# A change to a kernel

A Trainium2 kernel in raw Bass. Each change is traced through the code before it is run; then its result is given, and at the end why.

## The inputs

From the reference program:

~~~python
D_MODEL = 1024
BATCH = 1
SEQ = 2048
DEPTH = 2
A_EXPAND = 2
A_WIDTH = A_EXPAND * D_MODEL
A_GROUPS = 8
A_GROUP_DIM = A_WIDTH // A_GROUPS
CHUNK = 128
HEAD_DIM = 64
Q_HEADS = D_MODEL // HEAD_DIM
KV_HEADS = 2
Q_PER_KV = Q_HEADS // KV_HEADS
WINDOW = 128
ROPE_THETA = 10000.0
EPS = 1e-6
kernel_name = "yoco_gmlp_swa_sink_hybrid"
_drawn_inputs = setup_inputs
def setup_inputs(seed: int = 0) -> dict:
    key = jax.random.key(seed)
    ks = jax.random.split(key, 24)
    na = DEPTH // 2
    nb = DEPTH - na
    D = D_MODEL
    f32 = jnp.float32
    nrm = lambda k, shape, s: jax.random.normal(k, shape, f32) * s
    x = nrm(ks[0], (BATCH, SEQ, D), 1.0)
    c = nrm(ks[1], (BATCH, D), 1.0)
    positions = jnp.broadcast_to(jnp.arange(SEQ, dtype=jnp.int32)[None, :], (BATCH, SEQ))
    return {
        "x": x,
        "c": c,
        "positions": positions,
        "a_norm": 1.0 + nrm(ks[2], (na, D), 0.02),
        "a_ada_w": nrm(ks[3], (na, D, 3 * D), 0.5 * D ** -0.5),
        "a_ada_b": nrm(ks[4], (na, 3 * D), 0.01),
        "a_w_in": nrm(ks[5], (na, D, 3 * A_WIDTH), D ** -0.5),
        "a_ln_g": 1.0 + nrm(ks[6], (na, A_WIDTH), 0.02),
        "a_ln_b": nrm(ks[7], (na, A_WIDTH), 0.02),
        "a_w_s": nrm(ks[8], (na, A_GROUPS, CHUNK, CHUNK), CHUNK ** -0.5),
        "a_b_s": 1.0 + nrm(ks[9], (na, A_GROUPS, CHUNK), 0.02),
        "a_w_out": nrm(ks[10], (na, A_WIDTH, D), A_WIDTH ** -0.5),
        "kv_norm": 1.0 + nrm(ks[11], (D,), 0.02),
        "w_kv": nrm(ks[12], (D, 2 * KV_HEADS * HEAD_DIM), D ** -0.5),
        "b_norm": 1.0 + nrm(ks[13], (nb, D), 0.02),
        "b_ada_w": nrm(ks[14], (nb, D, 3 * D), 0.5 * D ** -0.5),
        "b_ada_b": nrm(ks[15], (nb, 3 * D), 0.01),
        "b_w_in": nrm(ks[16], (nb, D, 2 * Q_HEADS * HEAD_DIM), D ** -0.5),
        "b_sinks": nrm(ks[17], (nb, Q_HEADS), 0.5),
        "b_w_out": nrm(ks[18], (nb, Q_HEADS * HEAD_DIM, D), (Q_HEADS * HEAD_DIM) ** -0.5),
        "final_norm": 1.0 + nrm(ks[19], (D,), 0.02),
    }
def setup_inputs(seed=0):
    import zlib
    import numpy as np
    out = dict(_drawn_inputs(seed))
    spreads = {}
    factors = {'a_norm': 8.0,
     'a_ada_b': 8.0,
     'a_ln_g': 25.585,
     'a_ln_b': 24.779,
     'a_b_s': 8.0,
     'kv_norm': 25.763,
     'b_norm': 25.378,
     'b_ada_b': 8.0,
     'b_sinks': 64.0,
     'final_norm': 7.924}
    for name, (base, spread) in spreads.items():
        noise = np.random.default_rng([zlib.crc32(name.encode()), seed]).standard_normal(out[name].shape)
        drawn = base * np.exp(spread * noise) if base else spread * noise
        out[name] = __import__('jax').numpy.asarray(drawn.astype(out[name].dtype))
    for name, factor in factors.items():
        out[name] = (out[name] * factor).astype(out[name].dtype)
    return out
~~~

## The kernel

This version passes the check below. Parts that the changes do not touch are left out, as marked.

~~~python
import concourse.bass as bass
from concourse import mybir
from contextlib import ExitStack
F32 = mybir.dt.float32
F32R = mybir.dt.float32r
I32 = mybir.dt.int32
U32 = mybir.dt.uint32
ALU = mybir.AluOpType
ACT = mybir.ActivationFunctionType
AXIS_X = mybir.AxisListType.X
P = 128
D = 1024
SEQ = 2048
WIDTH = 2 * D
KT = D // P
T = 512
NG = SEQ // T
NC = T // P
GROUPS = 8
# ... lines 20 to 34 left out
U_V, U_UZ, U_AO, A_UNITS = 0, 8, 24, 32
FIRST_B = A_UNITS * NG
# ... lines 37 to 40 left out
        for kind in "qz":
# ... lines 42 to 47 left out
        for kind in "qz":
# ... lines 49 to 57 left out
    for ku in range(2):
# ... lines 59 to 61 left out
B_UNITS, B_STARTS = b_order()
B_AT = {unit: ub for ub, unit in enumerate(B_UNITS)}
UNITS = FIRST_B + len(B_UNITS)
# ... lines 65 to 68 left out
    slots, first = [], 0
# ... lines 70 to 73 left out
        first = edge
# ... lines 75 to 79 left out
def unit_of(pc):
    return B_UNITS[pc // 8] + (pc % 8,) if 0 <= pc < B_PIECES else (None, 0, 0, 0, 0)
def by_halves(u):
    if u < FIRST_B:
        return u % 2 == 0 and u % A_UNITS != U_AO + 6
    kind, g, n, ku = B_UNITS[u - FIRST_B]
    return kind == "kv" or ku == 0 or (kind == "b" and n == 1 and g < NG - 1)
def freed(u, hh):
# ... lines 88 to 101 stand in the diff
    found = []
    for last in (pc - 1, pc):
        kind, g, n, ku, k = unit_of(last)
        if kind == "z" and ku == 1 and k % 2 == 1 and (k == 7) == (last == pc):
            found.append((g, n, k))
    return found
def keys_in(s):
    for g in range(NG):
        ready = 8 * B_AT[("kv", g, 0, 0)] + 9
# ... lines 111 to 120 left out
def yoco_kernel(nc, x, c, positions, a_norm, a_ada_w, a_ada_b, a_w_in, a_ln_g, a_ln_b, a_w_s, a_b_s,
# ... lines 122 to 124 left out
    with ctx:
# ... lines 126 to 129 left out
        K = 1024
        def region(size):
            at = here[0]
            here[0] += size
            return at
        def place(name, at, shape, dt):
            return nc.alloc_sbuf_tensor_at(name, [P] + shape, dt, offset=at)
        raw_at, whi_at = region(16 * K), region(16 * K)
        h_at, y_at, v_at = region(32 * K), region(32 * K), region(32 * K)
        x_at, x1_at, gt, sp_at = region(16 * K), region(16 * K), region(16 * K), region(12 * K)
        ga_at = region(4 * K)
        raw = [place(f"w_raw{p}", raw_at + 8 * K * p, [4, 512], F32) for p in range(2)]
        whi = [place(f"w_hi{p}", whi_at + 8 * K * p, [4, 512], F32R) for p in range(2)]
        wlo = [place(f"w_lo{p}", raw_at + 8 * K * p, [4, 512], F32R) for p in range(2)]
        def as_kv(w):
            return w[:].rearrange("p a (b n) -> p (a b) n", b=2)
# ... lines 146 to 176 left out
        kw = place("kw", sp_at + 4 * K, [T], F32)
        kvf = place("kvf", sp_at + 6 * K, [5, 2 * P], F32)
        df = place("df", sp_at + 11 * K, [NC, HEAD], F32)
        obt = place("obt", v_at + 28 * K + 512, [2, P], F32)
        gb_at = region(4 * K)
        gate_a = place("gate_a", ga_at, [D], F32)
        gate_b = place("gate_b", gb_at, [D], F32)
        wh = [place(f"wh{n}", w_at, [T], F32) for n, w_at in enumerate((x_at + 12 * K, x_at + 14 * K,
# ... lines 185 to 196 stand in the diff
        junk = place("junk", region(4 * K), [D], F32)
        ident = place("ident", region(512), [P], F32)
        ones = place("ones", region(512), [P], F32)
        keep = place("keep", region(512), [P], F32)
        prev = place("prev", region(512), [P], F32)
        bias0 = place("bias0", region(512), [P], F32)
        vec = place("vec", region(ROWS * 4), [ROWS], F32)
        stats = place("stats", region(NC * 4 * 6 * 4), [NC, 4, 6], F32)
        small_at = region(SMALL)
# ... lines 206 to 222 left out
        rden = place("rden", region(32), [2, 4], F32)
# ... lines 224 to 230 left out
        tables = nc.dram_tensor("rope_tables", [NG, P, 2, T], F32).ap()
# ... lines 232 to 238 stand in the diff
            s = ctx.enter_context(nc.semaphore(name))
            per[name] = per_group
            return s
        def at(name, i, k):
            return per[name] * i + k
        raw_in = [sem(f"raw_in{q}") for q in range(4)]
# ... lines 245 to 248 left out
        x1_out = sem("x1_out", 64)
# ... lines 250 to 256 stand in the diff
        piece_done, kv_full = sem("piece_done"), sem("kv_full", 3)
        pe_pro, ada_mm = sem("pe_pro"), sem("ada_mm")
        xt_full = sem("xt_full", 8)
        mix_full = sem("mix_full", 16)
# ... lines 261 to 267 stand in the diff
        x1_sq, t1_hi, kv_copied = sem("x1_sq", 1), sem("t1_hi", 8), sem("kv_copied", 4)
        kv_hi_done, k_dup, q_hi = sem("kv_hi_done", 2), sem("k_dup", 2), sem("q_hi", 8)
# ... lines 270 to 279 stand in the diff
        vs_ready, z_used, mix_used, y_done, y_lo = (sem("vs_ready", 8), sem("z_used", 16), sem("mix_used", 16),
# ... lines 281 to 312 left out
        def final_chunk(pc):
            kind, g, n, ku, k = unit_of(pc)
            if kind != "b" or n != 1 or ku != 1:
                return None
            if by_halves(FIRST_B + pc // 8):
                return (g, k - 4) if k >= 4 else None
            return (g, k // 2) if k % 2 == 1 else None
        def keep_y(eng, g, cnk):
# ... lines 321 to 334 stand in the diff
                if n < U_UZ:
                    j, kt = n // 2, 4 * (n % 2) + 2 * hh
                    sp.dma_start(there, wa[:, kt:kt + 2, WIDTH + 512 * j:WIDTH + 512 * j + 512]) \
                        .then_inc(raw_in[2 * p + hh], 16)
                elif n < U_AO:
                    g, kt = (n - U_UZ) // 2, 4 * (n % 2) + 2 * hh
                    sp.dma_start(there[:, :, 0:GD], wa[:, kt:kt + 2, GD * g:GD * g + GD]) \
                        .then_inc(raw_in[2 * p + hh], 16)
                    sp.dma_start(there[:, :, GD:2 * GD], wa[:, kt:kt + 2, 2 * WIDTH + GD * g:2 * WIDTH + GD * g + GD]) \
                        .then_inc(raw_in[2 * p + hh], 16)
                else:
                    k, nn = (n - U_AO) // 2, n % 2
                    sp.dma_start(there, wo[:, 4 * k + 2 * hh:4 * k + 2 * hh + 2, 512 * nn:512 * nn + 512]) \
# ... lines 348 to 364 stand in the diff
                        sp.wait_ge(piece_done, pieces(u - 2, freed(u - 2, hh)))
                    if u < FIRST_B:
# ... lines 367 to 369 left out
            def load_x(n):
                if n >= 1:
                    sp.wait_ge(xt_full, at("xt_full", n - 1, 8))
                sp.dma_start(xs[:], x[0, T * n:T * n + T, :].rearrange("(c p) d -> p c d", p=P)).then_inc(x_in, 16)
            def ada_piece(piece, kts=range(KT)):
                w = (a_ada_w if piece < 3 else b_ada_w)[0]
                for kt in kts:
                    n = KT * piece + kt
                    if n >= 4:
                        sp.wait_ge(ada_used, n - 3)
                    sp.dma_start(adw[:, n % 4, :], w[P * kt:P * kt + P, D * (piece % 3):D * (piece % 3) + D]) \
                        .then_inc(ada_in[n % 4], 16)
            def keep_turned(i, kt):
                m, _ = stage_of(i, kt)
# ... lines 384 to 391 left out
            def load_xk(g, part):
                first, n = ((0, 4), (4, 2), (6, 2))[part]
# ... lines 394 to 406 stand in the diff
                    sp.dma_start(zo[n % 2][32 * q:32 * q + 32, :], tt[n % 2][o:o + 32, :]).then_inc(sw_in[n % 2], 16)
# ... lines 408 to 416 left out
            for i in range(NG):
# ... lines 418 to 422 left out
                for j in range(4):
# ... lines 424 to 426 left out
                    if i == 0:
# ... lines 428 to 448 stand in the diff
                            .then_inc(fn_in, 16)
                if i >= 1:
                    sp.wait_ge(t1_full, at("t1_full", i - 1, 8))
# ... lines 452 to 458 stand in the diff
                    unit(first + U_AO + n)
                    if i >= 1 and n == 3:
                        keep_turned(i - 1, GROUPS - 1)
# ... lines 462 to 472 left out
            for s, slot in enumerate(SLOTS):
# ... lines 474 to 486 left out
                for k, pc in enumerate(slot):
                    u = FIRST_B + pc // 8
                    for hh in range(2):
                        if freed(u, hh) == pc % 8 + 1 and u + 2 < UNITS:
                            sp.wait_ge(piece_done, pieces(u, freed(u, hh)))
                            b_half(u + 2, hh)
                    kind, ug, n, ku, q = unit_of(pc)
                    if kind == "z" and n == 1 and q == 7:
# ... lines 495 to 500 left out
                        if ku == 1 and ug < NG - 1:
                            sp.wait_ge(roped, at("roped", ug, 8))
                            sp.dma_start(cs[:], tables[ug + 1]).then_inc(cs_in, 16)
# ... lines 504 to 509 left out
                    kind, ug, n, ku, q = unit_of(pc - 1)
# ... lines 511 to 536 left out
        def _(pool):
# ... lines 538 to 560 left out
            g.tensor_scalar(fexp[:], fexp[:], -1.0 / 32, 0.0, ALU.mult, ALU.add)
# ... lines 562 to 564 left out
            g.tensor_tensor(freq[:], freq[:], sign[:], ALU.mult).then_inc(pool_pro, 1)
            def lo(u, halves=(0, 1)):
                p = u % 2
                for hh in halves:
                    rows_ = slice(2 * hh, 2 * hh + 2)
# ... lines 570 to 575 stand in the diff
                pool.drain()
                g.tensor_tensor(dst_, tmp, mhalf[:, 0:tmp.shape[1]], ALU.pow).then_inc(signal, 1)
# ... lines 578 to 585 left out
            lo(1)
            pool.drain()
            pool.wait_ge(ws_in, 16)
            g.affine_select(out=wsn[:], in_=wsn[:], compare_op=ALU.is_ge, fill=0.0, base=0,
                            pattern=[[0, GROUPS], [-1, P]], channel_multiplier=1).then_inc(pool_mask, 1)
            for i in range(NG):
                first = A_UNITS * i
                lo(first + 2)
                if i >= 1:
# ... lines 595 to 600 stand in the diff
                pool.drain()
                g.tensor_tensor(v_rs[:], v_tmp[:], mhalf[:], ALU.pow).then_inc(v_rstd, 1)
                for n in range(10, 32):
# ... lines 604 to 615 stand in the diff
                    pool.nop(nofuse=True)
# ... lines 617 to 624 stand in the diff
                    pool.wait_ge(ready, a + 1)
                    last = g.affine_select(out=pt[:, 2 + m].rearrange("p (h q) -> p h q", h=4),
# ... lines 627 to 629 left out
                last.then_inc(pt_masked, 1)
            def normalise(a):
                pool.wait_ge(r_ready, a + 1)
                p4 = pp[:, a % 2, :, 1:P + 1]
                g.tensor_tensor(p4, p4, rden[:, a % 2, :, None].broadcast_to([P, 4, P]), ALU.mult) \
                    .then_inc(p_norm, 1)
            def tasks(pc):
                cnk = final_chunk(pc - 2)
                if cnk is not None:
# ... lines 639 to 646 stand in the diff
                    mask(a - 1)
                if 0 <= a < ATT:
# ... lines 649 to 654 left out
        def _(act):
            s_ = nc.scalar
            load_rows(act, ROW_SOURCES[4:], rows_in[1])
            act.wait_ge(dve_pro, 1)
            s_.activation(sct[:], vec[:, ROW_C:ROW_C + KT], ACT.Tanh, scale=0.5).then_inc(act_pro, 1)
            def hi(u, halves=(0, 1)):
                p = u % 2
                for hh in halves:
# ... lines 663 to 668 stand in the diff
            def x_squares(n):
                for cnk in range(NC):
# ... lines 671 to 679 left out
            def h_round(n, kt):
                b = kt % 4 if n else 4 + kt % 4
# ... lines 682 to 689 stand in the diff
                    last = s_.activation(dst_, bank(b), ACT.Identity, bias=sa[:, kt:kt + 1], scale=ga[:, kt:kt + 1])
                last.then_inc(h_hi, 1)
# ... lines 692 to 699 stand in the diff
                s_.activation(xks[m][:, 0, :], bank(b), ACT.Copy, scale=vec[:, ROW_KVN + kt:ROW_KVN + kt + 1])
                s_.activation(hbs[m][:, 0, :], bank(b), ACT.Identity, bias=sb_[:, kt:kt + 1], scale=gb[:, kt:kt + 1]) \
                    .then_inc(t1_hi, 1)
            x_squares(0)
            hi(0)
            hi(1)
            act.dma_start(wsn[:], a_w_s.rearrange("o g t s -> t (o g) s")).then_inc(ws_in, 16)
            act.dma_start(bsh[:], a_b_s.rearrange("o g t -> o (g t)").broadcast_to([P, GROUPS * P])) \
                .then_inc(bs_in, 16)
            act.dma_start(gate_a[:], a_ada_b[:, 2 * D:3 * D].broadcast_to([P, D])).then_inc(bc_in, 16)
            act.dma_start(gate_b[:], b_ada_b[:, 2 * D:3 * D].broadcast_to([P, D])).then_inc(bc_in, 16)
            act.dma_start(sinks[:], b_sinks.broadcast_to([P, HEADS])).then_inc(bc_in, 16)
# ... lines 712 to 714 left out
            for i in range(NG):
                first = A_UNITS * i
                if i >= 1:
                    x1_squares(i - 1)
                for j in range(4):
                    hi(first + 2 * j + 2)
                    for cnk in range(NC):
                        act.wait_ge(piece_done, pieces(first + U_V + 2 * j + 1, 2 * cnk + 2))
                        dst_ = vy[:, 2048 * j:2048 * j + 2048].rearrange("p (g c n) -> p g c n", g=2, c=NC)
# ... lines 724 to 729 stand in the diff
                        .then_inc(pos_in, 16)
                def y_round(ku):
                    if ku == 0 and i == 0:
# ... lines 733 to 738 stand in the diff
                        act.wait_ge(y_done, at("y_done", i, 2 * ku + t // 2 + 1))
                        s_.activation(y_hl[ku % 2][:, t, 0, :], vy[:, T * (4 * ku + t):T * (4 * ku + t) + T],
                                      ACT.Copy).then_inc(y_hi, 1)
                for g in range(GROUPS):
                    if i >= 1 and g >= 1:
                        turned_round(i - 1, g - 1, 6 + (g - 1) % 2)
                    hi(first + U_UZ + 2 * g + 2)
                    if g == GROUPS - 1:
# ... lines 747 to 750 left out
                    for ft in range(2):
                        act.wait_ge(piece_done, pieces(first + U_UZ + 2 * g + 1, 2 * ft + 2))
                        s_.activation(gu[:, ft, :], bank(ft), ACT.Gelu_apprx_tanh).then_inc(u_gelu, 1)
                    for ft in range(2):
# ... lines 755 to 760 stand in the diff
                if i >= 1:
                    turned_round(i - 1, GROUPS - 1, 7)
                hi(first + U_AO + 2)
                hi(first + U_AO + 3)
                if i == 0:
                    for j in range(NG):
                        s_.activation(tabo[:, j], tabo[:, j], ACT.Sin).then_inc(sin_done, 1)
# ... lines 768 to 772 left out
                hi(first + U_AO + 5)
                y_round(3)
                hi(first + U_AO + 6)
                hi(first + U_AO + 7)
                if i < NG - 1:
                    for kt in range(KT):
                        h_round(i + 1, kt)
                        if kt == 3:
                            hi(first + A_UNITS, (0,))
# ... lines 782 to 789 stand in the diff
            def oz_round(a):
                g, hg = a // STEPS, a % STEPS // 4
                for m in range(2):
                    n = 2 * hg + m
                    act.wait_ge(o_done, a + 1)
                    if g < NG - 1:
# ... lines 796 to 799 left out
                        there = ozs[m]
                    else:
                        there = oz_tile(g, n)
# ... lines 803 to 806 left out
                    s_.activation(there[:, 0, :], zg[:, n, :], ACT.Copy).then_inc(oz_hi, 1)
                if g < NG - 1:
                    oz_pairs[0] += 1
            def tasks(pc):
                kind, g, n, ku, k = unit_of(pc)
                if kind == "kv" and k == 7:
                    if g >= 1:
                        act.wait_ge(vf_shifted, g)
                    for cnk in range(NC):
# ... lines 816 to 819 left out
                        s_.activation(kvf[:, cnk + 1, :], bank(cnk, 2 * P), ACT.Copy).then_inc(kv_copied, 1)
                if kind == "z" and ku == 1 and k % 2 == 1:
# ... lines 822 to 825 left out
                    s_.activation(zg[:, m, :], bank(m % 4), ACT.Tanh, scale=0.5).then_inc(zb_tanh, 1)
                kind2, g2, n2, ku2, k2 = unit_of(pc - 4)
                if kind2 == "q" and ku2 == 1 and k2 % 2 == 1:
# ... lines 829 to 831 left out
                        act.wait_ge(s_full, STEPS * (g2 - 1) + 4 * (m // 2) + 4)
# ... lines 833 to 840 stand in the diff
                    squares(xr_of(*cnk), ssq2[:, cnk[1]:cnk[1] + 1]).then_inc(x2_sq, 1)
                kt = turned_at(pc - 1)
                if kt is not None:
                    turned_round(NG - 1, kt, 4 + kt % 2)
            def kv_round(g, kh):
                rows_, cols_ = slice(64 * kh, 64 * kh + 64), slice(P + HEAD * kh, P + HEAD * kh + HEAD)
                act.wait_ge(d_f, at("d_f", g, kh + 1))
                s_.activation(ks[rows_, kh, 0, P:5 * P], kw[rows_, :], ACT.Copy)
                s_.activation(vst[:, 1:5, kh, 0:HEAD], kvf[:, 1:5, cols_], ACT.Copy)
                s_.activation(dst[:, :, kh, 0:HEAD], df[:], ACT.Copy).then_inc(kv_hi_done, 1)
            def kv_double(g, kh):
                here_, there = slice(64 * kh, 64 * kh + 64), slice(64 - 64 * kh, 128 - 64 * kh)
# ... lines 853 to 855 left out
            for s, slot in enumerate(SLOTS):
                a = s - PRO_SLOTS
                if 0 <= a - 1 < ATT:
# ... lines 859 to 864 left out
                    s_.activation(pt[:, 0, :], bank(6), ACT.Copy).then_inc(pt_hi, 1)
# ... lines 866 to 883 left out
                for k, pc in enumerate(slot):
                    tasks(pc)
                    if k == values_after(slot) and 0 <= a - 1 < ATT:
# ... lines 887 to 891 left out
                        s_.activation(ot[64:P], low[:, :, 1, :], ACT.Copy).then_inc(o_low, 1)
# ... lines 893 to 900 left out
        def _(dve):
# ... lines 902 to 905 left out
            v.tensor_copy(vec[:], bank(0, ROWS)).then_inc(dve_pro, 1)
# ... lines 907 to 913 left out
            def ada_sum(piece):
                for kt in range(KT):
# ... lines 916 to 918 left out
                    if kt == 0:
                        if piece >= 1:
                            dve.wait_ge(ada_mm, piece)
                        v.tensor_scalar(acc[:], adw[:, n % 4, :], sc[:, 0:1], None, ALU.mult) \
                            .then_inc(ada_used, 1)
                    else:
                        v.scalar_tensor_tensor(acc[:], adw[:, n % 4, :], sc[:, kt:kt + 1], acc[:],
                                               ALU.mult, ALU.add).then_inc(ada_used, 1)
            def ada_columns(b, col, row_bias, row_norm, g_dst, s_dst, signal=None):
# ... lines 928 to 930 left out
                last = v.scalar_tensor_tensor(g_dst, g_dst, 1.0, cols(row_norm, KT), ALU.add, ALU.mult)
# ... lines 932 to 945 left out
            def h_rest(n, kt):
                dve.wait_ge(h_hi, at("h_hi", n, kt + 1))
                v.tensor_tensor(h[:, kt, 1, :], hfx[:, kt % 2, :], h[:, kt, 0, :].bitcast(F32), ALU.subtract) \
                    .then_inc(h_lo, 1)
# ... lines 950 to 980 left out
            def turned_rest(i, kt, b):
                m, _ = stage_of(i, kt)
# ... lines 983 to 990 left out
            for i in range(NG):
                first = A_UNITS * i
                def v_stats(j):
                    for cnk in range(NC):
                        dve.wait_ge(v_gelu, at("v_gelu", i, 4 * j + cnk + 1))
                        src = vy[:, 2048 * j:2048 * j + 2048].rearrange("p (g c n) -> p g c n", g=2, c=NC)
                        v.bn_stats(stats[:, cnk, j, :], src[:, :, cnk, :])
                if i == 0:
# ... lines 999 to 1004 left out
                    v.tensor_copy(wst[:].rearrange("p g t -> p (g t)"), ps[:, 2048:3072]).then_inc(dve_pro, 1)
                    dve.wait_ge(ada_mm, 3)
                    v.tensor_tensor(gate_a[:], gate_a[:], ps[:, 3072:4096], ALU.add).then_inc(dve_pro, 1)
# ... lines 1008 to 1017 left out
                    v.tensor_tensor(gate_b[:], gate_b[:], ps[:, 2048:3072], ALU.add).then_inc(dve_pro, 1)
# ... lines 1019 to 1031 left out
                def uz_group(g):
# ... lines 1033 to 1052 left out
                    for ft in range(2):
                        dve.wait_ge(mix_full, at("mix_full", i, 2 * g + ft + 1))
                        v.scalar_tensor_tensor(gu[:, ft, :].rearrange("p (c t) -> p c t", c=NC),
# ... lines 1056 to 1058 left out
                                               ALU.mult, ALU.add).then_inc(mix_used, 1)
                    dve.drain()
                    v.tensor_tensor(vy[:, 1024 * g:1024 * g + 1024].rearrange("p (f t) -> p f t", f=2),
                                    wz[:], gu[:], ALU.mult).then_inc(y_done, 1)
                def y_rest(ku):
                    dve.drain()
                    for t in range(4 * ku, 4 * ku + 4):
                        dve.wait_ge(y_hi, at("y_hi", i, t + 1))
                        y = y_hl[ku % 2]
                        v.tensor_tensor(y[:, t % 4, 1, :], vy[:, T * t:T * t + T], y[:, t % 4, 0, :].bitcast(F32),
                                        ALU.subtract).then_inc(y_lo, 1)
# ... lines 1070 to 1085 left out
                def a_residual(n, cnk):
                    dve.wait_ge(piece_done, pieces(first + U_AO + 6 + n, 2 * cnk + 2))
# ... lines 1088 to 1099 left out
            def rope_start(b, n, whole, read):
                dve.drain()
                v.tensor_tensor(whole[:], bank(b), cs[:, 0, :], ALU.mult)
                v.tensor_tensor(tt[n % 2][:], bank(b), cs[:, 1, :], ALU.mult).then_inc(read, 1)
# ... lines 1104 to 1107 left out
            def kv_shift(g, kh):
# ... lines 1109 to 1119 left out
                v.tensor_tensor(df[:], kvf[:, 1:5, cols_], kvf[:, 0:4, cols_], ALU.subtract).then_inc(d_f, 1)
# ... lines 1121 to 1129 left out
            def oz_rest(a):
                g, hg = a // STEPS, a % STEPS // 4
                for m in range(2):
                    n = 2 * hg + m
                    there = ozs[m] if g < NG - 1 else oz_tile(g, n)
# ... lines 1135 to 1137 left out
            def tasks(pc):
                kind, g, n, ku, k = unit_of(pc)
# ... lines 1140 to 1182 left out
                if cnk is not None:
# ... lines 1184 to 1187 left out
                    v.scalar_tensor_tensor(xr_of(q, k), xr_of(q, k), r2[:, k:k + 1], fn[:],
                                           ALU.mult, ALU.mult).then_inc(final, 1)
            for s, slot in enumerate(SLOTS):
# ... lines 1191 to 1208 left out
                if 0 <= a - 1 < ATT:
                    dve.wait_ge(pt_hi, a)
                    v.tensor_tensor(pt[:, 1, :], bank(6), pt[:, 0, :].bitcast(F32), ALU.subtract).then_inc(pt_lo, 1)
                before = keys_in(s - 1) if s else None
                now = keys_in(s)
                for k, pc in enumerate(slot):
# ... lines 1215 to 1233 left out
                    if k == values_after(slot) and 0 <= a - 1 < ATT:
# ... lines 1235 to 1242 left out
                        v.scalar_tensor_tensor(gated, obt[:], 0.5, gated, ALU.mult, ALU.mult).then_inc(o_done, 1)
# ... lines 1244 to 1250 left out
        def _(pe):
# ... lines 1252 to 1260 left out
            def ada_columns(piece, b, col):
                pe.wait_ge(ada_used, KT * (piece + 1))
# ... lines 1263 to 1266 left out
            def ada_rows(piece, b):
                pe.wait_ge(ada_used, KT * (piece + 1))
# ... lines 1269 to 1301 left out
            def spatial_row_sums():
                pe.wait_ge(dve_pro, 2)
# ... lines 1304 to 1307 left out
            def unit(u, piece, bank_free=None, after=None):
                for k in range(8):
                    j, hh = order(u, k)
                    if k in ((0, 4) if by_halves(u) else (0, 1)):
                        pe.wait_ge(w_lo, 2 * u + hh + 1)
# ... lines 1313 to 1334 left out
            for i in range(NG):
                first = A_UNITS * i
                def v_slab(j):
# ... lines 1338 to 1342 left out
                    for ku in range(2):
                        u = first + U_V + 2 * j + ku
                        pe.wait_ge(h_lo, at("h_lo", i, 4 * ku + 4))
# ... lines 1346 to 1348 left out
                if i == 0:
# ... lines 1350 to 1353 left out
                    pe.wait_ge(dve_pro, 3)
# ... lines 1355 to 1363 left out
                for g in range(GROUPS):
# ... lines 1365 to 1375 left out
                    if i == 0 and g == 0:
                        pe.wait_ge(dve_pro, 4)
# ... lines 1378 to 1430 left out
            def p_transposes(a):
                pe.wait_ge(p_norm, a + 1)
# ... lines 1433 to 1438 left out
            def values(a):
                g, hg, blk, kh, h0 = step_of(a)
                pe.wait_ge(kv_lo_done, at("kv_lo_done", g, kh + 1))
                pe.wait_ge(pt_masked, a + 1)
# ... lines 1443 to 1448 left out
            def start_free(kind, g, n, j):
# ... lines 1450 to 1466 left out
                elif g < NG - 1:
                    pe.wait_ge(bo_read, at("bo_read", g, 1 + j))
                elif j < 2:
                    pe.wait_ge(p_exp, ATT)
                elif j == 2:
                    pe.wait_ge(pt_lo, ATT)
                else:
                    pe.wait_ge(o_done, ATT)
# ... lines 1475 to 1481 stand in the diff
                for cnk in range(NC):
                    if kt == 0:
                        start_free("kv", g, 0, cnk)
                    tok = slice(P * cnk, P * cnk + P)
                    last = split3(bank(cnk, 2 * P), (r[:, kt, 0, tok], r[:, kt, 1, tok]),
                                  (as_kv(whi[p])[:, kt, :], as_kv(wlo[p])[:, kt, :]), kt == 0, kt == KT - 1)
# ... lines 1488 to 1490 left out
            def b_piece(pc):
                kind, g, n, ku, k = unit_of(pc)
                u = FIRST_B + pc // 8
                if kind == "kv":
                    kv_piece(u, g, k)
# ... lines 1496 to 1502 stand in the diff
                    else:
                        pe.wait_ge(oz_lo, at("oz_lo", g, 4 * ku + 4))
                elif k == 0 and n == 0:
                    for part in (2 * ku, 2 * ku + 1):
                        pe.wait_ge(hb_in[part], at(f"hb_in{part}", g, 16))
                if ku == 0 and hh == 0:
                    start_free(kind, g, n, j)
                if kind == "b":
# ... lines 1511 to 1536 left out
def kernel(**inputs):
# ... lines 1538 to 1542 left out
    for name in _INS:
        a = np.ascontiguousarray(inputs[name])
        arrays[f"in_{name}"] = a
        args.append(nc.dram_tensor(f"in_{name}", a.shape, mybir.dt.from_np(a.dtype), kind="ExternalInput").ap())
    args.append(nc.dram_tensor("out_y", (1, SEQ, D), F32, kind="ExternalOutput").ap())
# ... lines 1548 to 1550 left out
~~~

## The check

Each version is built for the chip and then run in the instruction-level simulator with its race detector on. The run must end, and the outputs must be finite and agree with the reference within bounds. A version can fail by a data race, a semaphore race, a deadlock, NaN or inf, wrong values, a read of memory that it has not written, or a refusal by the build. The simulator fills memory that was never written with NaN and refuses most reads of bytes that still belong to an earlier tile.

## Change 1, to the kernel above

~~~diff
--- before.py
+++ after.py
@@ -88,14 +88,16 @@
     return 4 + 4 * hh if by_halves(u) else 8
 def order(u, k):
     return (k % 4, k // 4) if by_halves(u) else (k // 2, k % 2)
-AFTER_FREE = 3
-def weights_at(pc):
-    found = []
-    for u in range(FIRST_B + 2, UNITS):
-        for hh in range(2):
-            if 8 * (u - 2 - FIRST_B) + freed(u - 2, hh) - 1 + AFTER_FREE == pc:
-                found.append((u, hh))
-    return found
+SPLIT_UNITS = [("kv", 0, 0)] + [(kind, n, ku) for kind in "qzb" for n in range(2) for ku in range(2)]
+SPLITS = 2 * len(SPLIT_UNITS)
+LOAD_STAGES = [(i, q) for i in range(NG) for q in range(1 if i else 4, 10)][:SPLITS]
+def split_at(i, q, later):
+    return LOAD_STAGES.index((i, q - later)) if (i, q - later) in LOAD_STAGES else None
+def splits_by(i, m):
+    return sum(1 for s, (g, _) in enumerate(LOAD_STAGES) if g <= i and s % 2 == m)
+def split_of(u, hh):
+    kind, g, n, ku = B_UNITS[u - FIRST_B]
+    return 2 * SPLIT_UNITS.index((kind, n, ku)) + hh
 def turned_at(pc):
     return (pc - 8) // 3 if pc >= 8 and pc % 3 == 2 and pc < 8 + 3 * KT else None
 def gates_at(pc):
@@ -185,12 +187,15 @@
                                                                        v_at + 29 * K + 512))]
         tt = [place(f"tt{n}", ga_at + 2 * K * n, [T], F32) for n in range(2)]
         zo = [place(f"zo{n}", gb_at + 2 * K * n, [T], F32) for n in range(2)]
-        fn = place("fn", region(4 * K), [D], F32)
-        cs = place("cs", region(4 * K), [2, T], F32)
+        fn_at, cs_at = region(4 * K), region(4 * K)
+        fn = place("fn", fn_at, [D], F32)
+        cs = place("cs", cs_at, [2, T], F32)
         hfx_at, xst_at = region(4 * K), region(4 * K)
         hfx = place("hfx", hfx_at, [2, T], F32)
         xr_end = place("xr_end", xst_at, [D], F32)
-        wbs = [place("wbs0", xst_at, [D], F32), place("wbs1", hfx_at, [D], F32)]
+        wsr = [place("wsr0", cs_at, [2, T], F32), place("wsr1", y_at + 24 * K, [2, T], F32)]
+        wsh = [place("wsh0", fn_at, [2, T], F32R), place("wsh1", y_at + 28 * K, [2, T], F32R)]
+        wsl = [place("wsl0", cs_at, [2, T], F32R), place("wsl1", y_at + 24 * K, [2, T], F32R)]
         xks = [place("xks0", xst_at, [2, T], F32R), place("xks1", v_at + 16 * K, [2, T], F32R)]
         hbs = [place("hbs0", hfx_at, [2, T], F32R), place("hbs1", v_at + 20 * K, [2, T], F32R)]
         ozs = [place("ozs0", xst_at, [2, T], F32R), place("ozs1", hfx_at, [2, T], F32R)]
@@ -232,7 +237,7 @@
         x1d = nc.dram_tensor("x1_kept", [NG, P, NC, D], F32).ap()
         xkd = nc.dram_tensor("kv_input", [NG, KT, P, 2, T], F32).ap()
         hbd = nc.dram_tensor("b_input", [NG, KT, P, 2, T], F32).ap()
-        wbod = nc.dram_tensor("b_out_gated", [KT, P, D], F32).ap()
+        wsd = nc.dram_tensor("b_weights_split", [SPLITS, 2, P, 2, T], F32).ap()
         ozd = nc.dram_tensor("oz_kept", [NG - 1, KT, P, 2, T], F32).ap()
         per = {}
         def sem(name, per_group=0):
@@ -250,7 +255,7 @@
         xk_out, hb_out = [sem(f"xk_out{n}") for n in range(2)], [sem(f"hb_out{n}") for n in range(2)]
         xk_in, hb_in = [sem(f"xk_in{n}", 16) for n in range(3)], [sem(f"hb_in{n}", 16) for n in range(4)]
         xr_in, xl_in = sem("xr_in", 16), sem("xl_in")
-        wb_in, wb_out = [sem(f"wb_in{n}") for n in range(2)], [sem(f"wb_out{n}") for n in range(2)]
+        split_in, split_out = [sem(f"split_in{n}") for n in range(2)], [sem(f"split_out{n}") for n in range(2)]
         sw_in = [sem(f"sw_in{n}") for n in range(2)]
         oz_in, oz_out = [sem(f"oz_in{n}", 16) for n in range(2)], [sem(f"oz_out{n}") for n in range(2)]
         y_out = sem("y_out", 64)
@@ -261,7 +266,7 @@
         t1_full = sem("t1_full", 8)
         kt_full = sem("kt_full", 1)
         s_full, pt_full, pv_full = sem("s_full"), sem("pt_full"), sem("pv_full")
-        w_hi = sem("w_hi")
+        w_hi, split_hi = sem("w_hi"), sem("split_hi")
         act_pro = sem("act_pro")
         x_sq, h_hi = sem("x_sq", 1), sem("h_hi", 8)
         v_gelu, u_gelu, z_tanh, y_hi = sem("v_gelu", 16), sem("u_gelu", 16), sem("z_tanh", 16), sem("y_hi", 16)
@@ -270,10 +275,10 @@
         p_exp, pt_hi, o_low = sem("p_exp"), sem("pt_hi"), sem("o_low")
         zb_tanh, oz_hi, x2_sq = sem("zb_tanh", 8), sem("oz_hi", 8), sem("x2_sq", 4)
         sin_done = sem("sin_done")
-        w_lo = sem("w_lo")
+        w_lo, split_lo = sem("w_lo"), sem("split_lo")
         pool_pro, pool_mask, zeroed = sem("pool_pro"), sem("pool_mask"), sem("zeroed")
         x_rstd, v_rstd, x1_rstd, x2_rstd = sem("x_rstd", 1), sem("v_rstd", 1), sem("x1_rstd", 1), sem("x2_rstd", 4)
-        p_norm, pt_masked, wb_gated = sem("p_norm"), sem("pt_masked"), sem("wb_gated")
+        p_norm, pt_masked, split_gated = sem("p_norm"), sem("pt_masked"), sem("split_gated")
         dve_pro, ada_used = sem("dve_pro"), sem("ada_used")
         x_norm, h_lo = sem("x_norm", 1), sem("h_lo", 8)
         v_mean = sem("v_mean", 1)
@@ -321,14 +326,14 @@
             eng.wait_ge(final, at("final", g, cnk + 1))
             eng.dma_start(out[0, T * g + P * cnk:T * g + P * cnk + P, :], xr_of(g, cnk)).then_inc(y_out, 16)
         def landed(u):
-            return 16 * sum(2 if w < FIRST_B and U_UZ <= w % A_UNITS < U_AO else 1 for w in range(u % 2, u + 1, 2))
+            return 16 * sum(2 if w >= FIRST_B or U_UZ <= w % A_UNITS < U_AO else 1 for w in range(u % 2, u + 1, 2))
         @block.sync
         def _(sp):
             wa = a_w_in[0].rearrange("(k p) n -> p k n", p=P)
             wo = a_w_out[0].rearrange("(k p) n -> p k n", p=P)
             wkv = w_kv.rearrange("(k p) n -> p k n", p=P)
             wb = b_w_in[0].rearrange("(k p) n -> p k n", p=P)
-            wbo = wbod.rearrange("k p n -> p k n")
+            wbo = b_w_out[0].rearrange("(k p) n -> p k n", p=P)
             def a_half(u, hh):
                 p, n = u % 2, u % A_UNITS
                 there = raw[p][:, 2 * hh:2 * hh + 2]
@@ -348,17 +353,31 @@
                         .then_inc(raw_in[2 * p + hh], 16)
             def b_half(u, hh):
                 p = u % 2
-                kind, g, n, ku = B_UNITS[u - FIRST_B]
-                there = raw[p][:, 2 * hh:2 * hh + 2]
+                for m, w in ((0, whi[p]), (1, wlo[p])):
+                    sp.dma_start(w[:, 2 * hh:2 * hh + 2].bitcast(F32), wsd[split_of(u, hh), m]) \
+                        .then_inc(raw_in[2 * p + hh], 16)
+            def load_split(s):
+                m, (kind, n, ku), hh = s % 2, SPLIT_UNITS[s // 2], s % 2
                 kt = 4 * ku + 2 * hh
+                if s >= 2:
+                    sp.wait_ge(split_out[m], 32 * (s // 2))
                 if kind == "kv":
-                    sp.dma_start(as_kv(raw[p])[:, 4 * hh:4 * hh + 4], wkv[:, 4 * hh:4 * hh + 4, :]) \
-                        .then_inc(raw_in[2 * p + hh], 16)
+                    there, src = wsr[m][:].rearrange("p a (b n) -> p (a b) n", b=2), wkv[:, 4 * hh:4 * hh + 4, :]
                 elif kind == "b":
-                    sp.dma_start(there, wbo[:, kt:kt + 2, 512 * n:512 * n + 512]).then_inc(raw_in[2 * p + hh], 16)
+                    there, src = wsr[m][:], wbo[:, kt:kt + 2, 512 * n:512 * n + 512]
                 else:
                     col = 512 * n + (D if kind == "z" else 0)
-                    sp.dma_start(there, wb[:, kt:kt + 2, col:col + 512]).then_inc(raw_in[2 * p + hh], 16)
+                    there, src = wsr[m][:], wb[:, kt:kt + 2, col:col + 512]
+                sp.dma_start(there, src).then_inc(split_in[m], 16)
+            def keep_split(s):
+                sp.wait_ge(split_lo, s + 1)
+                sp.dma_start(wsd[s, 0], wsh[s % 2][:].bitcast(F32)).then_inc(split_out[s % 2], 16)
+                sp.dma_start(wsd[s, 1], wsl[s % 2][:].bitcast(F32)).then_inc(split_out[s % 2], 16)
+            def split_stage(i, q):
+                for later, act_ in ((2, keep_split), (0, load_split)):
+                    s = split_at(i, q, later)
+                    if s is not None:
+                        act_(s)
             def unit(u):
                 for hh in range(2):
                     if u >= 2:
@@ -394,13 +413,6 @@
                 load_turned(xkd, xk_out, g, first, n, xk_in[part])
             def load_hb(g, part):
                 load_turned(hbd, hb_out, g, 2 * part, 2, hb_in[part])
-            def load_wb(kt):
-                if kt >= 2:
-                    sp.wait_ge(wb_out[kt % 2], 16 * (kt // 2))
-                sp.dma_start(wbs[kt % 2][:], b_w_out[0, P * kt:P * kt + P, :]).then_inc(wb_in[kt % 2], 16)
-            def keep_wb(kt):
-                sp.wait_ge(wb_gated, kt + 1)
-                sp.dma_start(wbod[kt], wbs[kt % 2][:]).then_inc(wb_out[kt % 2], 16)
             def swap_halves(n):
                 for q in range(4):
                     o = 32 * (q ^ 1)
@@ -428,21 +440,19 @@
                         ada_piece(2 + j)
                     if j == 1 and i < NG - 1:
                         load_x(i + 1)
-                if i == 1:
-                    for n in range(2):
-                        sp.wait_ge(wb_out[n], 16 * KT // 2)
+                    split_stage(i, j)
                 for g in range(GROUPS + 1):
-                    if i == 0 and g >= 1:
-                        if g == 1:
-                            sp.wait_ge(h_lo, at("h_lo", 0, 8))
-                        load_wb(g - 1)
                     unit(first + U_UZ + 2 * g)
                     unit(first + U_UZ + 2 * g + 1)
-                    if i == 0 and g >= 2:
-                        keep_wb(g - 2)
                     if i >= 1 and g >= 2:
                         keep_turned(i - 1, g - 2)
-                    if i == 1 and g == 2:
+                    if i == 0 and g == 0:
+                        sp.wait_ge(ada_used, 6 * KT)
+                    if g < GROUPS:
+                        split_stage(i, 4 + g)
+                    if i == NG - 1 and g == 2:
+                        for m in range(2):
+                            sp.wait_ge(split_out[m], 32 * splits_by(NG - 1, m))
                         sp.wait_ge(tab_out, 16 * NG)
                         sp.dma_start(cs[:], tables[0]).then_inc(cs_in, 16)
                         sp.dma_start(fn[:], final_norm.rearrange("(o n) -> o n", o=1).broadcast_to([P, D])) \
@@ -452,7 +462,6 @@
                 else:
                     for n in range(2, 6):
                         unit(first + U_AO + n)
-                    keep_wb(KT - 1)
                     sp.wait_ge(tab_out, 16 * NG)
                 sp.dma_start(x1[:], x[0, T * i:T * i + T, :].rearrange("(c p) d -> p c d", p=P)).then_inc(x1_in, 16)
                 for n in range(2 if i else 6, 10):
@@ -570,6 +579,19 @@
                     pool.wait_ge(w_hi, 2 * u + hh + 1)
                     g.tensor_tensor(wlo[p][:, rows_], raw[p][:, rows_], whi[p][:, rows_].bitcast(F32),
                                     ALU.subtract).then_inc(w_lo, 1)
+            def split(i, q):
+                s = split_at(i, q, 1)
+                if s is None:
+                    return
+                m, (kind, n, ku) = s % 2, SPLIT_UNITS[s // 2]
+                if kind == "b":
+                    pool.wait_ge(dve_pro, 4)
+                    pool.wait_ge(split_in[m], 16 * (s // 2 + 1))
+                    pool.nop(nofuse=True)
+                    g.tensor_tensor(wsr[m][:], wsr[m][:], gate_b[:, None, 512 * n:512 * n + 512].broadcast_to([P, 2, T]),
+                                    ALU.mult).then_inc(split_gated, 1)
+                pool.wait_ge(split_hi, s + 1)
+                g.tensor_tensor(wsl[m][:], wsr[m][:], wsh[m][:].bitcast(F32), ALU.subtract).then_inc(split_lo, 1)
             def rstd(dst_, src, tmp, signal):
                 pool.nop(nofuse=True)
                 g.tensor_scalar(tmp, src, 1.0 / D, EPS, ALU.mult, ALU.add)
@@ -595,6 +617,8 @@
                     x1_stage(i - 1)
                 for n in range(3, 10):
                     lo(first + n)
+                    if n % 2 == 1:
+                        split(i, (n - 3) // 2)
                 pool.wait_ge(v_mean, at("v_mean", i, 1))
                 pool.nop(nofuse=True)
                 g.tensor_scalar(v_tmp[:], mv[:, :, 1], 1.0, EPS, ALU.mult, ALU.add)
@@ -604,12 +628,8 @@
                     lo(first + n)
                     if n == 13 and i < NG - 1:
                         x_stage(i + 1)
-                    if i == 0 and n % 2 == 0 and 12 <= n < 12 + 2 * KT:
-                        kt = (n - 12) // 2
-                        pool.wait_ge(dve_pro, 4)
-                        pool.wait_ge(wb_in[kt % 2], 16 * (kt // 2 + 1))
-                        pool.nop(nofuse=True)
-                        g.tensor_tensor(wbs[kt % 2][:], wbs[kt % 2][:], gate_b[:], ALU.mult).then_inc(wb_gated, 1)
+                    if n % 2 == 1 and n < 27:
+                        split(i, (n - 3) // 2)
                 if i == NG - 1:
                     pool.wait_ge(y_done, at("y_done", i, 8))
                     pool.wait_ge(mix_full, at("mix_full", i, 16))
@@ -617,8 +637,9 @@
                     g.memset(ks[:, :, :, 0:P].bitcast(F32), 0.0)
                     g.memset(vst[:, 0].bitcast(F32), 0.0)
                     g.memset(kvf[:, 0, P:2 * P], 0.0).then_inc(zeroed, 1)
-                lo(first + 32)
-                lo(first + 33)
+                else:
+                    lo(first + 32)
+                    lo(first + 33)
             x1_stage(NG - 1)
             def mask(a):
                 for m, ready in ((0, pt_hi), (1, pt_lo)):
@@ -639,8 +660,6 @@
                     q, k = cnk
                     pool.wait_ge(x2_sq, at("x2_sq", q, k + 1))
                     rstd(r2[:, k:k + 1], ssq2[:, k:k + 1], r2t[:, k:k + 1], x2_rstd)
-                for u, hh in weights_at(pc):
-                    lo(u, (hh,))
             for s, slot in enumerate(SLOTS):
                 a = s - PRO_SLOTS
                 if 0 <= a - 1 < ATT:
@@ -663,6 +682,18 @@
                     rows_ = slice(2 * hh, 2 * hh + 2)
                     act.wait_ge(raw_in[2 * p + hh], landed(u))
                     s_.activation(whi[p][:, rows_], raw[p][:, rows_], ACT.Copy).then_inc(w_hi, 1)
+            def split(i, q):
+                s = split_at(i, q, 1)
+                if s is None:
+                    return
+                m = s % 2
+                if SPLIT_UNITS[s // 2][0] == "b":
+                    act.wait_ge(split_gated, s + 1 - 2 * SPLIT_UNITS.index(("b", 0, 0)))
+                else:
+                    act.wait_ge(split_in[m], 16 * (s // 2 + 1))
+                if s >= 2:
+                    act.wait_ge(split_out[m], 32 * (s // 2))
+                s_.activation(wsh[m][:], wsr[m][:], ACT.Copy).then_inc(split_hi, 1)
             def squares(src, total):
                 act.drain()
                 return s_.activation(junk[:], src, ACT.Square, accum_out=total)
@@ -682,8 +713,6 @@
                 act.wait_ge(xt_full, at("xt_full", n, kt + 1))
                 if kt >= 2:
                     act.wait_ge(h_lo, at("h_lo", n, kt - 1))
-                elif n == 1 and kt == 0:
-                    act.wait_ge(wb_out[1], 16 * KT // 2)
                 elif n >= 2 and kt == 0:
                     act.wait_ge(hb_out[0], 16 * KT * (n - 1))
                 for dst_ in (hfx[:, kt % 2, :], h[:, kt, 0, :]):
@@ -692,8 +721,6 @@
             def turned_round(i, kt, b):
                 m, before = stage_of(i, kt)
                 act.wait_ge(t1_full, at("t1_full", i, kt + 1))
-                if i == 0 and kt == 0:
-                    act.wait_ge(wb_out[0], 16 * KT // 2)
                 if before:
                     act.wait_ge(xk_out[m], 16 * before)
                     act.wait_ge(hb_out[m], 16 * before)
@@ -724,6 +751,7 @@
                         s_.activation(dst_[:, :, cnk, :], bank(cnk).rearrange("p (g n) -> p g n", g=2),
                                       ACT.Gelu_apprx_tanh).then_inc(v_gelu, 1)
                     hi(first + 2 * j + 3)
+                    split(i, j)
                 if i == 0:
                     act.wait_ge(ada_used, 6 * KT)
                     act.dma_start(tabi[:], positions.rearrange("o (n t) -> o n t", n=NG).broadcast_to([P, NG, T])) \
@@ -733,6 +761,7 @@
                         act.wait_ge(tab_ready, NG)
                     elif ku == 1:
                         act.wait_ge(piece_done, pieces(first + U_UZ + 15, 8))
+                        act.wait_ge(split_out[1], 32 * splits_by(i, 1))
                     elif ku >= 2:
                         act.wait_ge(piece_done, pieces(first + U_AO + 2 * ku - 3, 8))
                     for t in range(4):
@@ -755,6 +784,7 @@
                         act.wait_ge(piece_done, pieces(first + U_UZ + 2 * g + 1, 2 * ft + 6))
                         s_.activation(wz[:, ft, :], bank(2 + ft), ACT.Tanh, scale=0.5).then_inc(z_tanh, 1)
                     hi(first + U_UZ + 2 * g + 3)
+                    split(i, 4 + g)
                     if g == 1 and i < NG - 1:
                         x_squares(i + 1)
                 y_round(1)
@@ -782,8 +812,6 @@
                         if kt == 5:
                             hi(first + A_UNITS, (1,))
                     hi(first + A_UNITS + 1)
-            hi(FIRST_B)
-            hi(FIRST_B + 1)
             x1_squares(NG - 1)
             act.wait_ge(y_lo, at("y_lo", NG - 1, 16))
             oz_pairs = [0]
@@ -833,8 +861,6 @@
                     whole = wh[(8 * g2 + m) % 3]
                     s_.activation(qs[0:64, 2 * m, :], whole[0:64, :], ACT.Copy, scale=SCALE)
                     s_.activation(qs[64:P, 2 * m + 1, :], whole[64:P, :], ACT.Copy, scale=SCALE).then_inc(q_hi, 1)
-                for u, hh in weights_at(pc):
-                    hi(u, (hh,))
                 cnk = final_chunk(pc - 1)
                 if cnk is not None:
                     act.wait_ge(bo_read, at("bo_read", cnk[0], cnk[1] + 5))
@@ -1475,7 +1501,7 @@
             def kv_piece(u, g, kt):
                 p = u % 2
                 if kt % 4 == 0:
-                    pe.wait_ge(w_lo, 2 * u + kt // 4 + 1)
+                    pe.wait_ge(raw_in[2 * p + kt // 4], landed(u))
                 if kt in (0, 4, 6):
                     part = (0, 4, 6).index(kt)
                     pe.wait_ge(xk_in[part], at(f"xk_in{part}", g, 16))
@@ -1496,7 +1522,7 @@
                     return
                 j, hh = order(u, k)
                 if k in ((0, 4) if by_halves(u) else (0, 1)):
-                    pe.wait_ge(w_lo, 2 * u + hh + 1)
+                    pe.wait_ge(raw_in[2 * (u % 2) + hh], landed(u))
                 if k == 0 and kind == "b":
                     if g < NG - 1:
                         pe.wait_ge(oz_in[ku], at(f"oz_in{ku}", g, 16))
~~~

### Trace

1. Hunks in order.
 - Helpers: `weights_at` and `AFTER_FREE` go; `SPLIT_UNITS`, `LOAD_STAGES`, `split_at`, `splits_by`, `split_of` come.
 - Placement: `wbs` goes; `wsr/wsh/wsl[0]` lie on `cs_at`/`fn_at`, and `[1]` on `y_at + 24K`/`+28K`.
 - DRAM: `wbod` is replaced by `wsd`.
 - Semaphores: `wb_*` go; `split_in/out/hi/lo/gated` come.
 - `landed` counts 2 for each B unit. `b_half` loads `whi` and `wlo` directly. `load_split`, `keep_split`, `split_stage` are added on SP.
 - The SP main loop gets `split_stage` calls, a wait on `ada_used`, and later loads of `cs` and `fn`.
 - Pool: `split` is added at odd n; the gating block and the B calls of `lo` go.
 - ACT: `split` is added per stage; waits on `wb_out` go; `y_round(1)` waits on `split_out[1]`; the B calls of `hi` go.
 - PE: B pieces wait on `raw_in` instead of `w_lo`.

2. Stage numbering. There are 1 + 12 = 13 split units, so `SPLITS` = 26. `LOAD_STAGES` gives group 0 q=4..9 (s=0..5), group 1 q=1..9 (s=6..14), group 2 q=1..9 (s=15..23), group 3 q=1,2 (s=24,25). A load at q is split at q+1 and kept at q+2, at most q=11. SP and ACT reach 11 with `4 + g`, g=7. Pool reaches 11 with n=25, `(25 - 3) // 2` = 11. All 26 are handled.

3. Staging buffers. `keep_split` adds 2 x 16 per split, and `load_split(s)` waits for `32 * (s // 2)`, everything issued on that parity. For s=2 that is 32. `split_stage` puts the keep (later 2) ahead of the load, so the keep of s-2 is already issued. `split_in[m]` is waited for at `16 * (s // 2 + 1)`, and load s+2 cannot be issued before `split_lo` reaches s+1. No foreign increment can satisfy either wait, so the Trainium skill's warning about two DMAs in flight sharing one semaphore (DMA page) is met by waiting for the full count.

4. Does `wsr1`/`wsh1` on the y region meet PE's reads of the second y buffer? In group i-1 SP ran `for n in range(2 if i else 6, 10)`. Its n=9 unit waits for `pieces(u - 2, freed(u - 2, hh))`, that is, all 8 pieces of U_AO+7. So SP is past those reads before any split load of group i. In the other direction `act.wait_ge(split_out[1], 32 * splits_by(i, 1))` guards `y_round(1)`: 96 for group 0, and s=5 is kept at stage 11. The placement of the group 0 scratch (`adw`, `tabi`) is left out; only the SP wait on `ada_used` is visible.

5. `cs` and `fn`: both loads follow `32 * splits_by(NG - 1, m)` = 416 for each parity. At group 3, g=2, stage 6, the last keep (stage 4) has been issued. The same wait puts every write of `wsd` before the first `b_half`.

6. B loads. `b_half` issues 2 DMAs per half and `landed` counts 2. Unit u+2 is loaded only after `piece_done` for that half of u, so PE's `raw_in` wait cannot be met early. The kv half is 4 rows of 256, 1024 elements, the same as `[2, 512]`. Unit 128 waits for all 8 pieces of unit 126, whose `whi`/`wlo` it overwrites. This closes.

7. ACT and Pool in the stages that are not "b". At q ACT runs `hi(first + 2q + 3)` and then split; Pool runs `lo(first + 2q + 3)` and then split. Pool needs `split_hi` from ACT, while ACT needs only DMA counts. The dependency runs one way. One extra item sits between on Pool: at n=13 `x_stage(i + 1)` precedes `split(i, 5)`.

8. The "b" kind reverses part of that. ACT executes `act.wait_ge(split_gated, s + 1 - 2 * SPLIT_UNITS.index(("b", 0, 0)))`, and the gate comes from Pool's `split` for the same s. The index is 1 + 4 + 4 = 9, so s=18 is the first "b" and waits for `split_gated` >= 1. By step 2, s=18 is loaded at (2, 15→q1, 16→q2, 17→q3, 18→q4), that is, (2, 4), and split at (2, 5).

9. Can Pool reach `split(2, 5)`? Pool at group 2, n=13 runs `lo(first + 13)`, then `if n == 13 and i < NG - 1: x_stage(i + 1)` with i=2, hence `x_stage(3)`, then `split(i, (13 - 3) // 2)` = `split(2, 5)`. So `split_gated` = 1 comes only after `x_stage(3)`.

10. What does `x_stage(3)` need? Its body is in left-out lines. It is the Pool stage for x that feeds `x_rstd`, and the sums it needs come from ACT's `x_squares`, which signals `x_sq`. The visible twin for x2 is `pool.wait_ge(x2_sq, ...)` followed by `rstd(...)`.
 ACT at group 2, g=1 runs: `hi(first + U_UZ + 2 * g + 3)` = `hi(first + 13)`, then `split(i, 4 + g)` = `split(2, 5)`, then `if g == 1 and i < NG - 1: x_squares(i + 1)` = `x_squares(3)`. So `x_squares(3)` sits after the wait on `split_gated`.

11. Could another event break the cycle? `split_gated` is incremented only in Pool's `split`, and no earlier s is "b", so its value is 0. The only visible `x_squares` calls are `x_squares(0)` and the one at g == 1, so the sums for group 3 have no earlier source. ACT is a strict FIFO by the Trainium skill's PSUM page, and each sequencer takes its waits in program order. ACT waits for Pool's gate, and Pool waits for ACT's `x_sq`.

12. Do groups 0 and 1 escape? At (0, 5) the split is s=0 (kv), and at (1, 5) it is s=9, unit 4 (a "q" unit). Both wait on `split_in` alone, so ACT goes on to `x_squares`. Group 3 has no x stage. Only group 2 hits the crossing, and there on every schedule.

13. SP afterwards: the keep of s=18 at (2, 6) waits for `split_lo` >= 19, which never comes. SP stops loading units and PE starves.

14. Weighing. The buffers, counts and layouts that can be seen close; the unseen placement of the group 0 scratch remains a minor risk of a race. The crossing in group 2 between `split_gated` and `x_sq` is certain on every order, given that `x_stage` waits for the squares it must use. The forecast is a deadlock: ACT in `split(2, 5)` and Pool in `x_stage(3)` wait on each other.

Verdict before the run: it deadlocks (chance of passing: 5 in 100).

### Result

The version deadlocked.

~~~text
DeadlockException: Deadlock detected!
simulate(): machine quiescent with 6 timeline(s) still parked — deadlock:
  Core 0: ACT waits for PL, PL waits for ACT.
  Core 0: ACT is stuck at I-3940 (EventSemaphore, just before kernel.py:696): split_gated (Sem188) is 0 and must be >= 1. PL I-2304 (TensorTensor, kernel.py:591) would add 1, but comes 5 instructions after I-2297, where PL is stuck; 7 more instructions would add to it.
  Core 0: PL is stuck at I-2297 (EventSemaphore, just before kernel.py:597): x_sq (Sem158) is 3 and must be >= 4. ACT I-3950 (Activation, kernel.py:699) would add 1, but comes 9 instructions after I-3940, where ACT is stuck.
  Core 0: PE is stuck at I-13888 (EventSemaphore, just before kernel.py:1280): w_lo (Sem177) is 156 and must be >= 157. PL I-2308 (TensorTensor, kernel.py:580) would add 1, but comes 7 instructions after I-2297, where PL is stuck; 99 more instructions would add to it.
  Core 0: DVE is stuck at I-6953 (TensorScalarPtr, kernel.py:1010): t1_hi (Sem165) is 9 and must be >= 10. ACT I-3955 (Activation, kernel.py:728) would add 1, but comes 12 instructions after I-3940, where ACT is stuck; 22 more instructions would add to it.
  Core 0: SP is stuck at I-785 (DMACopy, kernel.py:374): split_lo (Sem178) is 18 and must be >= 19. PL I-2306 (TensorTensor, kernel.py:594) would add 1, but comes 6 instructions after I-2297, where PL is stuck; 7 more instructions would add to it.
~~~

## Trying a fix

Steps 8 to 11 found it: ACT at I-3940 in `split(2, 5)` needs `split_gated` >= 1, PL at I-2297 in `x_stage(3)` needs `x_sq` >= 4. The repair must put `x_squares(i + 1)` before ACT's gated split, matching Pool's order at n=13.

~~~diff
--- before.py
+++ after.py
@@ -785,7 +785,7 @@
                         s_.activation(wz[:, ft, :], bank(2 + ft), ACT.Tanh, scale=0.5).then_inc(z_tanh, 1)
                     hi(first + U_UZ + 2 * g + 3)
-                    split(i, 4 + g)
                     if g == 1 and i < NG - 1:
                         x_squares(i + 1)
+                    split(i, 4 + g)
                 y_round(1)
                 if i >= 1:
~~~

Both engines now treat the x stage before the split at stage 5, and `x_squares` likely needs only the load that SP issues at j == 1. The remaining gated splits, stages 6 to 10 of group 2 and 2 and 3 of group 3, meet no such crossing in the printed lines. No count or space changes. The direct B loads have not yet run, and the unseen scratch placement may hide a race; both leave moderate risk. Chance of passing: 80 in 100.

The patched version passed the check.

The run confirms that the crossing is gone and that the outputs, which rest on the direct B loads, agree with the reference; the patched version was not run on a chip. The patch cures the fault and keeps every wait. It gives up ACT's freedom to round splits 0 and 9 before `x_squares(i + 1)`. The "must" of the try is too strict: Pool's block at `n == 13` is another place to break the cycle. The try guessed what `x_squares` needs, since its body is left out.

## Why change 1 failed

The rule comes from the code and the message: in-order queues must not wait in a ring, each for something that the next issues only after its own wait in that ring.

Before the change `x_stage` stood at the same place on Pool. Only SP's `keep_wb` waited directly for the gating signal `wb_gated`; ACT waited for the gates through `wb_out`. That was safe because all gates were in group 0: ACT ran `x_squares(1)` ahead of its waits on `wb_out`, and Pool issued the last gate ahead of `x_stage(2)`.

A chip would hang too (not run): the Trainium skill's page on debugging hangs lists an unsatisfiable set of semaphore waits as a cause.

The trace in hindsight. The forecast of the trace was right. Steps 8 to 11 decided it.

Step 12 is false in "Both wait on `split_in` alone": s=9 also waits for `split_out[1]` >= 32 * 4 = 128. Step 7 is false in "The dependency runs one way": for s >= 2 ACT's `split_out` wait rests on `keep_split(s - 2)`, which waits for Pool's `split_lo` >= s - 1. Pool meets that at least two stages earlier, in its `split` of s - 2.

Steps 9 to 11 rested on the left-out body of `x_stage`; the message's `x_sq` wait settles it. Step 4 left the group 0 placement of `adw` and `tabi` open; the patched version keeps that placement and passed. Its "only the SP wait on `ada_used` is visible" is false: the diff also shows ACT's `act.wait_ge(ada_used, 6 * KT)` ahead of the load of `tabi`.

To carry over. When a new handshake makes one in-order engine wait for another, compare the order of the old and new handshakes on every queue that they link, for every group, especially the first trip in which a conditional wait such as the "b" gate becomes active.
